# A change to a kernel

A Trainium2 kernel in Tile. Each change is traced through the code before it is run; then its result is given, and at the end why.

## The inputs

From the reference program:

~~~python
D_MODEL = 1024
BATCH = 1
SEQ = 512
DEPTH = 1
N_MEM = 256
GDN_HEADS = 8
GDN_DK = 128
GDN_DV = 128
GDN_KW = GDN_HEADS * GDN_DK
GDN_VW = GDN_HEADS * GDN_DV
SHORT_CONV = 4
CHUNK = 64
CONV_CH = D_MODEL
CONV_WIDTH = 31
XATTN_HEADS = 4
XATTN_HD = D_MODEL // XATTN_HEADS
D_FF = 2816
QKV_W = 2 * GDN_KW + GDN_VW
IN_SIZES = (QKV_W, GDN_VW, GDN_HEADS, GDN_HEADS, 2 * CONV_CH, 2 * D_MODEL)
IN_WIDTH = QKV_W + GDN_VW + 2 * GDN_HEADS + 2 * CONV_CH + 2 * D_MODEL
DN_ALPHA = (2 * DEPTH) ** 0.25
DN_BETA = (8 * DEPTH) ** -0.25
LN_EPS = 1e-5
RMS_EPS = 1e-6
kernel_name = "hybrid_gdn_conformer_deepnorm_block"
_first_inputs = setup_inputs
_narrow_inputs = setup_inputs
~~~

The reference program's inputs, by name, type and shape:

~~~text
x: float32 [1, 512, 1024]
mem: float32 [1, 256, 1024]
ffn1_wg: float32 [1, 1024, 2816]
ffn1_wu: float32 [1, 1024, 2816]
ffn1_wd: float32 [1, 2816, 1024]
ln1_g: float32 [1, 1024]
ln1_b: float32 [1, 1024]
w_in: float32 [1, 1024, 8208]
gdn_conv_qkv: float32 [1, 4, 3072]
gdn_a_log: float32 [1, 8]
gdn_dt_bias: float32 [1, 8]
gdn_norm_g: float32 [1, 128]
w_gdn_out: float32 [1, 1024, 1024]
conv_dw_w: float32 [1, 31, 1024]
conv_dw_b: float32 [1, 1024]
conv_ln_g: float32 [1, 1024]
conv_ln_b: float32 [1, 1024]
w_conv_out: float32 [1, 1024, 1024]
b_conv_out: float32 [1, 1024]
w_mix_out: float32 [1, 1024, 1024]
ln2_g: float32 [1, 1024]
ln2_b: float32 [1, 1024]
w_xq: float32 [1, 1024, 1024]
w_xkv: float32 [1, 1024, 2048]
w_xo: float32 [1, 1024, 1024]
ln3_g: float32 [1, 1024]
ln3_b: float32 [1, 1024]
ffn2_wg: float32 [1, 1024, 2816]
ffn2_wu: float32 [1, 1024, 2816]
ffn2_wd: float32 [1, 2816, 1024]
ln4_g: float32 [1, 1024]
ln4_b: float32 [1, 1024]
~~~

## The kernel

This version passes the check below. Parts that the changes do not touch are left out, as marked.

~~~python
from contextlib import ExitStack, contextmanager
import numpy as np
import concourse.bass as bass
import concourse.tile as tile
from concourse import mybir
F32 = mybir.dt.float32
F32R = mybir.dt.float32r
AF = mybir.ActivationFunctionType
ALU = mybir.AluOpType
AX = mybir.AxisListType
PSUM = bass.MemoryType.PSUM
DRAM = bass.MemoryType.DRAM
P = 128
SEQ = 512
D = 1024
KT = D // P
NT = SEQ // P
DFF = 2816
FT = DFF // P
NMEM = 256
HEADS = 8
XH = 4
CW = 31
PAD = CW - 1
NCHK = SEQ // P
LATE = 20000
PACE = dict(k=(6.6, 1.6, 4.6, 2.8), i=(28, 2, 3, 2, 2.3, 2, 2.5), b=(7.8, 1.25), s=(3.2, 2.1, 2.2, 1.8, 2.4, 2.1, 2.2, 1.5, 1.5, 3), q=(8, 5.5), v=(7.2,))
SLIP = 0
PAIRS = (2, 1)
GLU = 8 - sum(PAIRS)
WB = 4
BANKS = dict(prep=2, inv=1, scan=1)
LN_EPS = 1e-5
RMS_EPS = 1e-6
ALPHA = 2.0 ** 0.25
C_SC = 0
C_DW = C_SC + 96
C_DWB = C_DW + 8 * CW
C_BCO = C_DWB + 8
C_CLG = C_BCO + 8
C_CLB = C_CLG + 8
C_GNG = C_CLB + 8
C_ALOG = C_GNG + 1
C_DTB = C_ALOG + 8
NPAR = C_DTB + 8
K_ID, K_U, K_V, K_ONE, K_M16 = [i * P for i in range(5)]
NCON = 5 * P
def bc(ap, shape):
    return ap.broadcast_to(shape)
def paced(steps, waits):
    for _, w in zip(steps, waits, strict=True):
        yield w
class Agenda:
    def __init__(self):
        self.now, self.jobs = 0, []
    def start(self, chain):
        self._go([self.now, chain])
    def _go(self, job):
        w = next(job[1], None)
        if w is not None:
            job[0] += w
            self.jobs.append(job)
    def step(self):
        due = [j for j in self.jobs if j[0] <= self.now]
        for j in sorted(due, key=lambda j: j[0]):
            self.jobs.remove(j)
            j[0] = max(j[0], self.now - SLIP)
            self._go(j)
    def finish(self):
        while self.jobs:
            self.now = max(self.now, min(j[0] for j in self.jobs))
            self.step()
class Weights:
    def __init__(self, kn, n, depth):
        self.kn, self.n, self.depth = kn, n, depth
        self.made, self.pos, self.tiles, self.places = 0, 0, {}, {}
    def _make(self):
        kn, i = self.kn, self.made
        nc = kn.nc
        w = kn.wp.tile([P, 1024], F32, name=f"w{i}", tag="w", bufs=3)
        pool, th, tl, bufs = self.places.pop(i, (kn.wp, "wh", "wl", WB))
        step = 1024 if pool is kn.wp and i else 512
        for j in range(0, 1024, 1024 if i else 512):
            s = slice(j, j + (1024 if i else 512))
            kn.in_order(nc.sync.dma_start(w[:, s], kn.a["wall"][i, :, s]))
        parts = []
        page = 1024 if pool is kn.wp else 512
        for j in range(0, 1024, step):
            if j % page == 0:
                ph = pool.tile([P, page], F32R, name=f"wh{i}_{j}", tag=th, bufs=bufs)
                pl = pool.tile([P, page], F32R, name=f"wl{i}_{j}", tag=tl, bufs=bufs)
            wh, wl = (t[:, j % page:j % page + step] for t in (ph, pl))
            kn.split(wh, wl, w[:, j:j + step])
            parts.append((wh, wl))
        self.tiles[i] = lambda s, e: tuple(t[:, s % step:(e - 1) % step + 1] for t in parts[s // step])
        self.made += 1
    def place(self, first, n, pool, th, tl, bufs):
        for i in range(self.pos + first, self.pos + first + n):
            assert i >= self.made
            self.places[i] = (pool, th, tl, bufs)
    def fill(self, n):
        while self.made < min(self.n, self.pos + n):
            self._make()
    def next(self):
        self.fill(1 + self.depth)
        t = self.tiles.pop(self.pos)
        self.pos += 1
        return t
class LayerNorm:
    def __init__(self, kn, pool, i, res, scale, eps, dst, to_x):
        self.kn, self.pool, self.eps, self.dst, self.to_x = kn, pool, eps, dst, to_x
        self.scale = scale
        nc = kn.nc
        self.gb = pool.tile([P, 2 * D], F32, name=kn.nm("lngb"), tag="lngb", bufs=1)
        nc.sync.dma_start(self.gb, kn.a[f"ln{i}"])
        self.rows, self.stats = [], []
        for t in range(NT):
            r = pool.tile([P, D], F32, name=kn.nm("row"), tag="row", bufs=NT)
            nc.sync.dma_start(r, res[t * P:(t + 1) * P, :])
            self.rows.append(r)
            self.stats.append(pool.tile([P, 2, 6], F32, name=kn.nm("st"), tag="st", bufs=NT))
    def during(self, t):
        if self.to_x and t >= 2:
            self.to_stream(t - 2)
    def after(self, half, t, ps):
        nc = self.kn.nc
        hs = slice(half * 512, (half + 1) * 512)
        r, st = self.rows[t], self.stats[t]
        nc.vector.scalar_tensor_tensor(r[:, hs], r[:, hs], self.scale, ps, op0=ALU.mult, op1=ALU.add)
        nc.vector.bn_stats(st[:, half], r[:, hs])
        if half:
            self.normalise(t)
    def normalise(self, t):
        nc, r, gb = self.kn.nc, self.rows[t], self.gb
        mv = self.pool.tile([P, 4], F32, name=self.kn.nm("mv"), tag="mv", bufs=NT)
        nc.vector.bn_aggr(mv[:, 0:2], self.stats[t])
        nc.vector.tensor_scalar(mv[:, 2:3], mv[:, 1:2], self.eps, None, op0=ALU.add)
        nc.gpsimd.tensor_tensor(mv[:, 3:4], mv[:, 2:3], self.kn.mh[:, 0:1], op=ALU.pow)
        hs = [slice(0, 512), slice(512, D)]
        for s in hs:
            nc.vector.scalar_tensor_tensor(r[:, s], r[:, s], mv[:, 0:1], gb[:, s], op0=ALU.subtract, op1=ALU.mult)
        for i, s in enumerate(hs):
            nc.vector.scalar_tensor_tensor(r[:, s], r[:, s], mv[:, 3:4], gb[:, D + 512 * i:D + 512 * (i + 1)],
                                           op0=ALU.mult, op1=ALU.add)
            nc.sync.dma_start(self.dst[t * P:(t + 1) * P, s], r[:, s])
    def to_stream(self, t):
        kn, r = self.kn, self.rows[t]
        for hf in range(2):
            tp = kn.gp()
            for c in range(4):
                k = 4 * hf + c
                kn.nc.tensor.transpose(tp[:, c * P:(c + 1) * P], r[:, k * P:(k + 1) * P], kn.ident)
            ks = slice(4 * hf, 4 * hf + 4)
            kn.split(kn.xh[:, t, ks, :], kn.xl[:, t, ks, :], tp.rearrange("p (k t) -> p k t", t=P))
    def rest(self):
        return self.kn.a_four_first({2: lambda: self.to_stream(2), 3: lambda: self.to_stream(3)})
class Keep:
    def __init__(self, kn, hi, lo):
        self.kn, self.hi, self.lo = kn, hi, lo
    def during(self, t):
        pass
    def after(self, half, t, ps):
        s = slice(half * 512, (half + 1) * 512)
        self.kn.split(self.hi[:, t, s], self.lo[:, t, s], ps)
class Kern:
    def __init__(self, nc, tc, ctx, a, nchunks):
        self.nc, self.tc, self.a = nc, tc, a
        self.wp = ctx.enter_context(tc.tile_pool(name="wp", bufs=1))
        self.cp = ctx.enter_context(tc.tile_pool(name="cp", bufs=1))
        self.accp = ctx.enter_context(tc.tile_pool(name="accp", bufs=1, space=PSUM))
        self.dr = ctx.enter_context(tc.tile_pool(name="dr", bufs=1, space=DRAM))
        self.W = Weights(self, nchunks, 2)
        self.n, self.agenda, self.first_loads = 0, None, False
        cp = self.cp
        self.xh = cp.tile([P, NT, KT, P], F32R, name="xh")
        self.xl = cp.tile([P, NT, KT, P], F32R, name="xl")
        self.con = cp.tile([P, NCON], F32, name="con")
        self.par = cp.tile([P, NPAR], F32, name="par")
        self.ident = self.con[:, K_ID:K_ID + P]
        self.mh = cp.tile([P, 8], F32, name="mh")
    def load_consts(self):
        nc = self.nc
        self.in_order(nc.sync.dma_start(self.con, self.a["con"]))
        self.in_order(nc.sync.dma_start(self.par, self.a["par"]))
        self.zs = []
        for i in range(3):
            z = self.dr.tile([8 * (16 * SEQ + 16)], F32, name=f"zs{i}")
            self.in_order(nc.sync.dma_start(z, self.a["zero"]))
            self.zs.append(z)
        nc.vector.memset(self.mh, -0.5)
    def in_order(self, ins):
        if self.first_loads:
            self.tc.keep_in_program_order(ins)
    def nm(self, s):
        self.n += 1
        return f"{s}_{self.n}"
    def psum(self, tag):
        return self.ps.tile([P, 512], F32, name=self.nm(tag), tag=tag, bufs=self.banks[tag])
    def acc(self):
        return self.accp.tile([P, 512], F32, name=self.nm("acc"), tag="acc", bufs=4)
    def gp(self):
        return self.psum("gp")
    @contextmanager
    def psum_pool(self, name, **banks):
        with self.tc.tile_pool(name=name, bufs=1, space=PSUM, reuse_waits="tile") as self.ps:
            self.banks = banks
            yield
    def split(self, hi, lo, src):
        self.nc.scalar.copy(hi, src)
        self.nc.vector.tensor_tensor(lo, src, hi.bitcast(F32), op=ALU.subtract)
    def pcol(self, c, n=1):
        return self.par[:, c:c + n]
    def pin(self, ins, cols):
        if self.agenda:
            self.tc.keep_in_program_order(ins)
            self.agenda.now += max(cols, P) / 2400
    def mm(self, out, **kw):
        self.pin(self.nc.tensor.matmul(out, **kw), out.shape[-1] * (1 if kw["lhsT"].dtype == F32R else 4))
    def transpose4(self, out, src):
        for c in range(4):
            s = slice(c * P, (c + 1) * P)
            self.pin(self.nc.tensor.transpose(out[:, s], src[:, s], self.ident), 2 * P)
    def a_steps(self, ps, w, xh, xl, lo, hi, nk=KT):
        for k in range(nk):
            wh, wl = w(k * P, (k + 1) * P)
            self.mm(ps[:, lo:hi], lhsT=wh, rhs=xh(k, lo, hi), start=(k == 0), stop=False)
            self.mm(ps[:, lo:hi], lhsT=wl, rhs=xh(k, lo, hi), start=False, stop=False)
            self.mm(ps[:, lo:hi], lhsT=wh, rhs=xl(k, lo, hi), start=False, stop=(k == nk - 1))
            yield k
    def a_mm(self, ps, w, xh, xl, lo, hi, mid=None):
        for k in self.a_steps(ps, w, xh, xl, lo, hi):
            if mid and k == KT // 2:
                mid()
    def x_hi(self, k, lo, hi):
        return self.xh[:, lo // P:hi // P, k, :]
    def x_lo(self, k, lo, hi):
        return self.xl[:, lo // P:hi // P, k, :]
    def a_tile(self, xh=None, xl=None, n=SEQ):
        xh, xl = xh or self.x_hi, xl or self.x_lo
        ps = self.acc()
        self.a_mm(ps, self.W.next(), xh, xl, 0, n)
        return ps
    def a_four_first(self, between):
        xh, xl = self.x_hi, self.x_lo
        ws = [self.W.next() for _ in range(4)]
        ps = [self.acc() for _ in range(4)]
        for i, (p, w) in enumerate(zip(ps, ws)):
            self.a_mm(p, w, xh, xl, 0, 256, between.get(i))
        for p, w in zip(ps, ws):
            self.a_mm(p, w, xh, xl, 256, 512)
        return ps
    def b_mm(self, ps, w, k2, th, tl, first, last):
        wh, wl = w(k2 * 512, (k2 + 1) * 512)
        mm = self.nc.tensor.matmul
        mm(ps, lhsT=th, rhs=wh, start=first, stop=False)
        mm(ps, lhsT=th, rhs=wl, start=False, stop=False)
        mm(ps, lhsT=tl, rhs=wh, start=False, stop=last)
    def b_form(self, nk, hi, lo, ln, nt=NT, tail=4, ahead=None):
        nch = nk // 2
        if ahead:
# ... lines 261 to 283 left out
    def ffn(self, i, first, res, dst, to_x):
        nc, tc = self.nc, self.tc
        with self.psum_pool(f"psf{i}", gp=4), tc.tile_pool(name=f"ffn{i}", bufs=1, reuse_waits="tile") as pool:
            if first:
                self.first_loads = True
                for k in range(KT):
                    if k % 2 == 0:
                        xs2 = pool.tile([P, D], F32, name=self.nm("xs"), tag="row", bufs=NT)
# ... lines 292 to 297 left out
            for f in range(FT):
# ... lines 299 to 302 left out
                s = pool.tile([P, SEQ], F32, name=self.nm("s"), tag="s", bufs=2)
                nc.scalar.activation(s, g, AF.Silu)
                nc.vector.tensor_tensor(s, s, u, op=ALU.mult)
                h = pool.tile([P, SEQ], F32R, name=self.nm("hh"), tag="hh", bufs=FT)
                l = pool.tile([P, SEQ], F32R, name=self.nm("hl"), tag="hl", bufs=FT)
# ... lines 308 to 317 left out
    def gating(self, mp, ab):
        nc = self.nc
        absb = mp.tile([16, SEQ], F32, name="absb", tag="ug0", bufs=1)
# ... lines 321 to 326 left out
        def new(s):
            return mp.tile(sh, F32, name=self.nm(s), tag=s, bufs=1)
        av, sp, e, d, s, s2, p = (new(x) for x in ("ga", "gsp", "ge", "gd", "gs", "gs2", "gpl"))
        self.beta, self.eg, self.edec, self.egl, self.g = (new(x) for x in ("beta", "eg", "edec", "egl", "g"))
        V = nc.vector
# ... lines 332 to 344 left out
        ea = mp.tile([P, HEADS], F32, name="ea", tag="ea", bufs=1)
# ... lines 346 to 350 left out
        self.gh, self.gl = (mp.tile(sh, F32R, name=n, tag=n, bufs=1) for n in ("gh", "gl"))
        self.split(self.gh, self.gl, self.g)
        self.later = mp.tile([P, P], F32R, name="later", tag="later", bufs=1)
        nc.scalar.copy(self.later, self.con[:, K_V:K_V + P])
        gf = self.g.rearrange("p c h -> p (c h)")
        cs = self.psum("prep")
# ... lines 357 to 360 left out
    def decay(self, mp, h):
        nc = self.nc
        ps = self.psum("prep")
        for i, (eng, g) in enumerate(((nc.vector, self.gh), (nc.vector, self.gl))):
            ug = mp.tile([P, NCHK, P], F32R, name=self.nm("ug"), tag=f"ug{i}", bufs=1)
# ... lines 366 to 368 left out
        dd = mp.tile([P, SEQ], F32, name=self.nm("dd"), tag="dd", bufs=9)
# ... lines 370 to 373 left out
    def conv4(self, ps, dst, mt):
        nc = self.nc
        w = lambda j: self.pcol(C_SC + 4 * mt + j)
        nc.scalar.activation(dst, ps, AF.Copy, scale=w(3))
        for j in (2, 1, 0):
            o = 3 - j
            nc.vector.scalar_tensor_tensor(dst[:, o:], ps[:, :SEQ - o], w(j), dst[:, o:], op0=ALU.mult, op1=ALU.add)
        nc.scalar.activation(dst, dst, AF.Silu)
    def pool_pin(self, ins):
        if self.agenda:
            self.tc.keep_in_program_order(ins)
    def pool_tt(self, out, x, y, op):
        self.pool_pin(self.nc.gpsimd.tensor_tensor(out, x, y, op=op))
    def rsqrt(self, x):
        self.pool_tt(x, x, self.mh[:, 0:4], ALU.pow)
    def sumsq(self, hp, out, x):
        for c in range(NCHK):
            jk = hp.tile([P, P], F32, name=self.nm("jk"), tag="jk", bufs=2)
            self.nc.scalar.activation(jk, x[:, c * P:(c + 1) * P], AF.Square, accum_out=out[:, c:c + 1])
    def scaled(self, hp, tag, bufs, src, s):
        t = hp.tile([P, SEQ], F32, name=self.nm(tag), tag=tag, bufs=bufs)
        for c in range(NCHK):
            self.nc.scalar.activation(t[:, c * P:(c + 1) * P], src[:, c * P:(c + 1) * P], AF.Copy, scale=s[:, c:c + 1])
        return t
    def head_k(self, hp, h, ps, dd, st):
        nc = self.nc
        sm = lambda s, bufs=4: hp.tile([P, NCHK], F32, name=self.nm(s), tag=s, bufs=bufs)
        kT = hp.tile([P, SEQ], F32, name=self.nm("kT"), tag="kT", bufs=2)
        self.conv4(ps, kT, 8 + h)
        yield
        tk = self.psum("prep")
        self.transpose4(tk, kT)
        rk, skb, skg, skd = sm("rk"), sm("skb"), sm("skg", 6), sm("skd", 6)
        self.sumsq(hp, rk, tk)
        yield
        nc.vector.tensor_scalar(rk, rk, RMS_EPS, None, op0=ALU.add)
        self.rsqrt(rk)
        nc.vector.tensor_tensor(skb, rk, self.beta[:, :, h], op=ALU.mult)
        nc.vector.tensor_tensor(skg, skb, self.eg[:, :, h], op=ALU.mult)
        nc.vector.tensor_tensor(skd, rk, self.edec[:, :, h], op=ALU.mult)
        kb = hp.tile([P, SEQ], F32, name=self.nm("kb"), tag="tmp", bufs=4)
        nc.vector.tensor_tensor(kb.rearrange("p (c d) -> p c d", d=P), tk.rearrange("p (c d) -> p c d", d=P),
                                bc(skb.unsqueeze(2), [P, NCHK, P]), op=ALU.mult)
        ktok = hp.tile([P, SEQ], F32, name=self.nm("ktok"), tag="ktok", bufs=3)
        nc.scalar.copy(ktok, tk)
        st.update(ktok=ktok, skg=skg, skd=skd)
        yield
        tkb = self.psum("prep")
        self.transpose4(tkb, kb)
        kbT = hp.tile([P, SEQ], F32, name=self.nm("kbT"), tag="tmp", bufs=4)
        nc.scalar.copy(kbT, tkb)
        d3 = dd.rearrange("p (c i) -> p c i", i=P)
        self.pool_tt(d3, d3, bc(rk.unsqueeze(2), [P, NCHK, P]), ALU.mult)
        st.update(kT=kT, dd=dd)
        yield
        mps = self.psum("prep")
        for c in range(NCHK):
            s = slice(c * P, (c + 1) * P)
            self.mm(mps[:, s], lhsT=kT[:, s], rhs=kbT[:, s], start=True, stop=True)
        MT = hp.tile([P, SEQ], F32, name=self.nm("MT"), tag="MT", bufs=3)
        nc.vector.tensor_tensor(MT, mps, dd, op=ALU.mult)
        st["MT"] = MT
        self.agenda.start(self.invert_blocks(hp, st))
        bm = hp.tile([P, SEQ], F32, name=self.nm("bm"), tag="bm", bufs=2)
        self.pool_tt(bm.rearrange("p (c i) -> p c i", i=P), MT.rearrange("p (c i) -> p c i", i=P),
                     bc(self.con[:, K_M16:K_M16 + P].unsqueeze(1), [P, NCHK, P]), ALU.mult)
        st["bm"] = bm
    def invert_blocks(self, hp, st):
        nc = self.nc
        B, S, n = 16, SEQ, 32
        blk = hp.tile([n, B, B], F32, name=self.nm("blk"), tag="blk", bufs=2)
        X = hp.tile([n, B, B], F32, name=self.nm("xb"), tag="xb", bufs=2)
        tmp = hp.tile([n, 64], F32, name=self.nm("xt"), tag="xt", bufs=2)
        def diag(sc):
            return sc.rearrange("(b r) -> b r", b=8)[:, 0:B * S].rearrange("b (j s) -> b j s", s=S)
        sc = self.dr.tile([8 * (B * S + B)], F32, name=self.nm("scm"), tag="scm", bufs=2)
        nc.sync.dma_start(sc[0:P * S].rearrange("(p s) -> p s", s=S), st["MT"])
        for c in range(NCHK):
            nc.sync.dma_start(blk[c * 8:c * 8 + 8], diag(sc)[:, :, c * P:c * P + B])
        yield PACE["b"][0]
        self.pool_pin(nc.gpsimd.tensor_scalar(X, blk.rearrange("p j i -> p i j"), -1.0, None, op0=ALU.mult))
        self.pool_pin(nc.gpsimd.memset(X.rearrange("p i j -> p (i j)")[:, 0:B * B:B + 1], 1.0))
        for c in range(1, B - 1):
            if c % 2 == 0:
                yield PACE["b"][1]
            r = B - 1 - c
            tv = tmp[:, 0:r * c].rearrange("p (r m) -> p r m", m=c)
            self.pool_tt(tv, bc(blk[:, c, c + 1:B].unsqueeze(2), [n, r, c]), bc(X[:, c:c + 1, 0:c], [n, r, c]), ALU.mult)
            self.pool_tt(X[:, c + 1:B, 0:c], X[:, c + 1:B, 0:c], tv, ALU.subtract)
        z = self.zs[self.zi % len(self.zs)]
        self.zi += 1
        for c in range(NCHK):
            nc.sync.dma_start(diag(z)[:, :, c * P:c * P + B], X[c * 8:c * 8 + 8])
        st["X"] = hp.tile([P, SEQ], F32, name=self.nm("X"), tag="X", bufs=3)
        nc.sync.dma_start(st["X"], z[0:P * S].rearrange("(p s) -> p s", s=S))
    def invert_rest(self, hp, st):
        nc = self.nc
        mm = self.mm
        yield
        X, MT = st["X"], st["MT"]
        Y = hp.tile([P, SEQ], F32, name=self.nm("Y"), tag="Y", bufs=3)
        nc.vector.transpose(Y, X)
        v3 = lambda x: x.rearrange("p (c i) -> p c i", i=P)
        cs = [slice(c * P, (c + 1) * P) for c in range(NCHK)]
        bm = st["bm"]
        t1 = self.psum("inv")
        for s in cs:
            mm(t1[:, s], lhsT=bm[:, s], rhs=X[:, s], start=True, stop=True)
        t1s = hp.tile([P, SEQ], F32, name=self.nm("t1"), tag="t1", bufs=2)
        nc.scalar.copy(t1s, t1)
        yield
        z = self.psum("inv")
        for s in cs:
            mm(z[:, s], lhsT=Y[:, s], rhs=t1s[:, s], start=True, stop=True)
        nc.vector.tensor_tensor(X, X, z, op=ALU.subtract)
        nc.vector.transpose(Y, X)
        yield
        G = 32
        g = lambda x, c: x[:, c * G:(c + 1) * G]
        t1 = self.psum("inv")
        t1s = hp.tile([P, SEQ], F32, name=self.nm("t1"), tag="t1", bufs=2)
        lows = [(slice(b, b + G), slice(b + G, b + 2 * G)) for b in (0, 2 * G)]
        for up, lo in lows:
            for c in range(NCHK):
                mm(g(t1[lo], c), lhsT=MT[up, c * P + lo.start:c * P + lo.stop], rhs=X[up, c * P + up.start:c * P + up.stop],
                   start=True, stop=True)
        nc.scalar.copy(t1s[lows[0][1], 0:NCHK * G], t1[lows[0][1], 0:NCHK * G])
        nc.scalar.copy(t1s[lows[1][1], 0:NCHK * G], t1[lows[1][1], 0:NCHK * G])
        yield
        z = self.psum("inv")
        zv = z[:, 0:NCHK * G].rearrange("p (c i) -> p c i", i=G)
        up, lo = lows[0]
        for c in range(NCHK):
            mm(g(z[lo], c), lhsT=Y[lo, c * P + lo.start:c * P + lo.stop], rhs=g(t1s[lo], c), start=True, stop=True)
        for u, l in lows:
            for c in range(NCHK):
                mm(g(z[u], c), lhsT=g(t1s[l], c), rhs=Y[l, c * P + l.start:c * P + l.stop], start=True, stop=True)
        nc.scalar.activation(v3(X)[lo, :, up], zv[lo], AF.Copy, scale=-1.0)
        for u, l in lows:
            nc.scalar.activation(v3(Y)[u, :, l], zv[u], AF.Copy, scale=-1.0)
        H = 64
        yield
        t1 = self.psum("inv")
        for c in range(NCHK):
            mm(t1[H:P, c * H:(c + 1) * H], lhsT=MT[0:H, c * P + H:(c + 1) * P], rhs=X[0:H, c * P:c * P + H],
               start=True, stop=True)
        t1s = hp.tile([P, SEQ], F32, name=self.nm("t1"), tag="t1", bufs=2)
        nc.scalar.copy(t1s[H:P, 0:NCHK * H], t1[H:P, 0:NCHK * H])
        yield
        z = self.psum("inv")
        for c in range(NCHK):
            mm(z[0:H, c * H:(c + 1) * H], lhsT=t1s[H:P, c * H:(c + 1) * H], rhs=Y[H:P, c * P + H:(c + 1) * P],
               start=True, stop=True)
        nc.scalar.activation(v3(Y)[0:H, :, H:P], z[0:H, 0:NCHK * H].rearrange("p (c i) -> p c i", i=H), AF.Copy, scale=-1.0)
        yk = self.scaled(hp, "t1", 2, Y, st["skg"])
        yield
        nw = self.psum("inv")
        for s in cs:
            mm(nw[:, s], lhsT=st["ktok"][:, s], rhs=yk[:, s], start=True, stop=True)
        nwT = X
        nc.scalar.activation(nwT, nw, AF.Copy, scale=-1.0)
        nc.vector.tensor_tensor(v3(st["ktok"]), v3(st["ktok"]), bc(st["skd"].unsqueeze(2), [P, NCHK, P]), op=ALU.mult)
        st["Y"], st["nwT"] = Y, nwT
    def head_q(self, hp, h, ps, st):
        nc = self.nc
        qT = hp.tile([P, SEQ], F32, name=self.nm("qT"), tag="qT", bufs=3)
        self.conv4(ps, qT, h)
        yield
        tq = self.psum("prep")
        self.transpose4(tq, qT)
        sq = hp.tile([P, NCHK], F32, name=self.nm("ssq"), tag="ssq", bufs=4)
        self.sumsq(hp, sq, tq)
        nc.vector.tensor_scalar(sq, sq, RMS_EPS, P * RMS_EPS, op0=ALU.add, op1=ALU.mult)
        yield
        aps = self.psum("prep")
        for c in range(NCHK):
            s = slice(c * P, (c + 1) * P)
            self.mm(aps[:, s], lhsT=st["kT"][:, s], rhs=qT[:, s], start=True, stop=True)
        AT = hp.tile([P, SEQ], F32, name=self.nm("AT"), tag="AT", bufs=3)
        nc.vector.tensor_tensor(AT, aps, st["dd"], op=ALU.mult)
        st.update(qT=qT, AT=AT, ssq=sq)
    def head_v(self, hp, h, ps, st):
        vT = hp.tile([P, SEQ], F32, name=self.nm("vT"), tag="tmp", bufs=4)
        self.conv4(ps, vT, 16 + h)
        yield
        tv = self.psum("prep")
        self.transpose4(tv, vT)
        st["vb"] = self.scaled(hp, "vb", 3, tv, self.beta[:, :, h])
    def head_z(self, hp, h, ps, st):
        z = hp.tile([P, SEQ], F32, name=self.nm("z"), tag="z", bufs=3)
        self.nc.scalar.activation(z, ps, AF.Silu)
        st["z"] = z
    def scan(self, mp, hp, h, st, ozs):
        nc = self.nc
        mm = self.mm
        S = None
        o = st["vb"]
        sso = hp.tile([P, NCHK], F32, name=self.nm("sso"), tag="sso", bufs=2)
        for c in range(NCHK):
            s = slice(c * P, (c + 1) * P)
            yield
            ps = self.acc() if c % 2 else self.psum("scan")
            a_v, a_1, a_2, a_s = (ps[:, i * P:(i + 1) * P] for i in range(4))
            mm(a_v, lhsT=st["Y"][:, s], rhs=st["vb"][:, s], start=True, stop=(c == 0))
            if c:
                mm(a_v, lhsT=st["nwT"][:, s], rhs=S, start=False, stop=True)
                mm(a_1, lhsT=st["qT"][:, s], rhs=S, start=True, stop=True)
            vn = hp.tile([P, P], F32, name=self.nm("vn"), tag="vn", bufs=2)
            nc.scalar.copy(vn, a_v)
            if c:
                nc.scalar.activation(o[:, s], a_1, AF.Copy, scale=self.eg[:, c, h:h + 1])
            yield
            if c < NCHK - 1:
                mm(a_s, lhsT=st["ktok"][:, s], rhs=vn, start=True, stop=True)
            mm(a_2, lhsT=st["AT"][:, s], rhs=vn, start=True, stop=True)
            if c < NCHK - 1:
                Sn = hp.tile([P, P], F32, name=self.nm("S"), tag="S", bufs=4)
                if c:
                    nc.vector.scalar_tensor_tensor(Sn, S, self.egl[:, c, h:h + 1], a_s, op0=ALU.mult, op1=ALU.add)
                else:
                    nc.vector.tensor_copy(Sn, a_s)
                S = Sn
            if c:
                nc.vector.tensor_tensor(o[:, s], o[:, s], a_2, op=ALU.add)
            else:
                nc.scalar.copy(o[:, s], a_2)
            jk = hp.tile([P, P], F32, name=self.nm("jk"), tag="jk", bufs=2)
            nc.scalar.activation(jk, o[:, s], AF.Square, accum_out=sso[:, c:c + 1])
        yield
        nc.vector.scalar_tensor_tensor(sso, sso, 1.0 / P, st["ssq"], op0=ALU.mult, op1=ALU.add)
        self.rsqrt(sso)
        v3 = o.rearrange("p (c d) -> p c d", d=P)
        nc.vector.tensor_tensor(v3, v3, bc(sso.unsqueeze(2), [P, NCHK, P]), op=ALU.mult)
        yield
        t = self.psum("scan")
        self.transpose4(t, o)
        oz = mp.tile([P, SEQ], F32, name=self.nm("oz"), tag="dd", bufs=9)
        nc.vector.scalar_tensor_tensor(oz, t, self.pcol(C_GNG), st["z"], op0=ALU.mult, op1=ALU.mult)
        ozs.append(oz)
    def glu(self, mp, m, pl, pg):
        nc = self.nc
        c = mp.tile([P, PAD + SEQ], F32, name=self.nm("c"), tag="c", bufs=8)
        self.pool_pin(nc.gpsimd.memset(c[:, 0:PAD], 0.0))
        nc.scalar.activation(c[:, PAD:], pg, AF.Sigmoid)
        nc.vector.tensor_tensor(c[:, PAD:], c[:, PAD:], pl, op=ALU.mult)
        return c
    def conv31(self, mp, m, c):
        nc = self.nc
        w = lambda j: self.pcol(C_DW + CW * m + j)
        a = mp.tile([P, SEQ], F32, name=self.nm("a31"), tag="a31", bufs=2)
        nc.vector.tensor_scalar(a, c[:, PAD:PAD + SEQ], w(CW - 1), self.pcol(C_DWB + m), op0=ALU.mult, op1=ALU.add)
        for j in range(CW - 2, 0, -1):
            nc.vector.scalar_tensor_tensor(a, c[:, j:j + SEQ], w(j), a, op0=ALU.mult, op1=ALU.add)
        nc.vector.scalar_tensor_tensor(c[:, 0:SEQ], c[:, 0:SEQ], w(0), a, op0=ALU.mult, op1=ALU.add)
    def conv_norm(self, mp, cs, t):
        nc = self.nc
        ts = slice(t * P, (t + 1) * P)
        zn = [mp.tile([P, 512], F32, name=self.nm("zn"), tag="a31", bufs=2) for _ in range(2)]
        st = mp.tile([P, 2, 6], F32, name=self.nm("st"), tag="st", bufs=2)
        mv = mp.tile([P, 4], F32, name=self.nm("mv"), tag="mv", bufs=2)
        tps = []
        for hf in range(2):
            tp = self.psum("prep")
            tps.append(tp)
            for i in range(4):
                nc.tensor.transpose(tp[:, i * P:(i + 1) * P], cs[4 * hf + i][:, ts], self.ident)
            nc.vector.bn_stats(st[:, hf], tp)
        nc.vector.bn_aggr(mv[:, 0:2], st)
        nc.vector.tensor_scalar(mv[:, 2:3], mv[:, 1:2], LN_EPS, None, op0=ALU.add)
        nc.gpsimd.tensor_tensor(mv[:, 3:4], mv[:, 2:3], self.mh[:, 0:1], op=ALU.pow)
        for hf in range(2):
            nc.vector.tensor_scalar(zn[hf], tps[hf], mv[:, 0:1], mv[:, 3:4],
                                    op0=ALU.subtract, op1=ALU.mult)
        yield
        for hf in range(2):
            tp = self.psum(("inv", "scan")[hf])
            for i in range(4):
                nc.tensor.transpose(tp[:, i * P:(i + 1) * P], zn[hf][:, i * P:(i + 1) * P], self.ident)
            for i in range(4):
                k = 4 * hf + i
                nc.scalar.activation(cs[k][:, ts], tp[:, i * P:(i + 1) * P], AF.Silu,
                                     bias=self.pcol(C_CLB + k), scale=self.pcol(C_CLG + k))
    def mixers(self, res, dst):
        nc, tc = self.nc, self.tc
        S = 512
        with tc.tile_pool(name="mix", bufs=1, reuse_waits="tile") as mp, ExitStack() as ctx:
            ctx.enter_context(self.psum_pool("psm", **BANKS))
            cs = []
            def glu(pl, pg):
                m = len(cs)
                cs.append(self.glu(mp, m, pl, pg))
                with tc.high_priority(offset=-LATE):
                    self.conv31(mp, m, cs[m])
            ps = self.first
            for m in range(2):
                glu(ps[2 * m], ps[2 * m + 1])
            self.gating(mp, self.a_tile())
            dds = []
            for m in range(2, GLU):
                if m > 2:
                    while len(dds) < HEADS * (m - 2) // (GLU - 3):
                        dds.append(self.decay(mp, len(dds)))
                glu(self.a_tile(), self.a_tile())
            ozs = []
            with tc.tile_pool(name="heads", bufs=1, reuse_waits="tile") as hp:
                bufs = dict(kT=2, qT=3, ktok=3, MT=3, AT=3, vb=3, X=3, Y=3, tmp=4, z=3, bm=2, t1=2)
                def page(tag, dt=F32):
                    return hp.tile([P, S], dt, name=self.nm("pg"), tag=tag, bufs=bufs[tag])
                early = ["ktok", "X", "MT", "AT"] * 2
                late = ["bm", "t1", "ktok", "X", "MT", "AT", "bm", "t1"]
                hi_tags = ["kT"] * 2 + ["qT"] * 3 + ["z"] * 3
                lo_tags = ["vb"] * 3 + ["Y"] * 3 + ["tmp"] * 2
                def pages(srcs):
                    hi, lo = [], []
                    for s, th, tl in zip(srcs, hi_tags, lo_tags):
                        hi.append(page(th, F32R))
                        lo.append(page(tl, F32R))
                        self.split(hi[-1], lo[-1], s)
                    return hi, lo
                def gate(tag):
                    sg = page(tag)
                    nc.scalar.activation(sg, self.a_tile(), AF.Sigmoid)
                    return sg
                yp = []
                def tile_job(done):
                    ps = self.acc()
                    for k in self.a_steps(ps, self.W.next(), self.x_hi, self.x_lo, 0, SEQ):
                        if k == KT - 1:
                            done(ps)
                        yield
                def gate_done(tag):
                    def done(ps):
                        yp.append(page(tag))
                        nc.scalar.activation(yp[-1], ps, AF.Sigmoid)
                    return done
                sts = [{} for _ in range(HEADS)]
                def on_k(h):
                    def chain(ps):
                        yield from paced(self.head_k(hp, h, ps, dds[h], sts[h]), PACE["k"])
                        yield from paced(self.invert_rest(hp, sts[h]), PACE["i"])
                        yield from paced(self.scan(mp, hp, h, sts[h], ozs), PACE["s"])
                    return lambda ps: agenda.start(chain(ps))
                def on_q(h):
                    return lambda ps: agenda.start(paced(self.head_q(hp, h, ps, sts[h]), PACE["q"]))
                def on_v(h):
                    return lambda ps: agenda.start(paced(self.head_v(hp, h, ps, sts[h]), PACE["v"]))
                self.agenda = agenda = Agenda()
                for p in range(HEADS + 2):
                    if p < HEADS:
                        jobs = [on_k(p), on_q(p), on_v(p)]
                    else:
                        jobs = [gate_done(t) for t in early[4 * (p - HEADS):4 * (p - HEADS) + 4]]
                    for _ in range(PAIRS[p] if p < len(PAIRS) else 0):
                        lin = []
                        jobs[1:1] = [lin.append, lambda ps, lin=lin: glu(lin[0], ps)]
                    if p >= 2:
                        jobs.insert(0, lambda ps, p=p: self.head_z(hp, p - 2, ps, sts[p - 2]))
                    for done in jobs:
                        for _ in tile_job(done):
                            agenda.step()
                agenda.finish()
                self.agenda = None
                oh, ol = pages(ozs)
                for t in range(NT):
                    for _ in self.conv_norm(mp, cs, t):
                        for m in (2 * t, 2 * t + 1):
                            ya = self.a_tile(lambda k, a, b: oh[k][:, a:b], lambda k, a, b: ol[k][:, a:b])
                            nc.vector.tensor_tensor(yp[m], yp[m], ya, op=ALU.mult)
                sgc = [gate(t) for t in late]
                ch, cl = pages([c[:, 0:S] for c in cs])
                yh, yl = [], []
                for m in range(8):
                    yc = self.a_tile(lambda k, a, b: ch[k][:, a:b], lambda k, a, b: cl[k][:, a:b])
                    nc.vector.scalar_tensor_tensor(sgc[m], yc, self.pcol(C_BCO + m), sgc[m], op0=ALU.add, op1=ALU.mult)
                    nc.vector.tensor_tensor(yp[m], yp[m], sgc[m], op=ALU.add)
                    h = mp.tile([P, S], F32R, name=self.nm("yh"), tag="dd", bufs=9)
                    l = mp.tile([P, S], F32R, name=self.nm("yl"), tag="c", bufs=8)
                    self.split(h, l, yp[m])
                    yh.append(h)
                    yl.append(l)
            ctx.close()
            with self.psum_pool("psl", gp=4), tc.tile_pool(name="ln2", bufs=1, reuse_waits="tile") as lp:
                ln = LayerNorm(self, lp, 2, res, ALPHA, LN_EPS, dst, True)
                self.b_form(KT, lambda k: yh[k], lambda k: yl[k], ln)
                self.first = ln.rest()
    def xattn(self, res, dst):
        nc, tc = self.nc, self.tc
        N = NMEM
        with self.psum_pool("psx", gp=4), tc.tile_pool(name="xat", bufs=1, reuse_waits="tile") as xp:
            qh, ql = [], []
            def qsplit(ps):
                h = xp.tile([P, SEQ], F32R, name=self.nm("qh"), tag="qh", bufs=8)
                l = xp.tile([P, SEQ], F32R, name=self.nm("ql"), tag="ql", bufs=8)
                self.split(h, l, ps)
                qh.append(h)
                ql.append(l)
            for ps in self.first:
                qsplit(ps)
            for m in range(4, KT):
                qsplit(self.a_tile())
            mh, ml = [], []
            for i in range(4):
                ms = xp.tile([P, 512], F32, name=self.nm("ms"), tag="ms", bufs=1)
                nc.sync.dma_start(ms, self.a["memT"][i])
                h = xp.tile([P, 512], F32R, name=self.nm("mmh"), tag="mmh", bufs=4)
                l = xp.tile([P, 512], F32R, name=self.nm("mml"), tag="mml", bufs=4)
                self.split(h, l, ms)
                mh.append(h)
                ml.append(l)
            mhk = lambda k: mh[k // 2][:, (k % 2) * N:(k % 2 + 1) * N]
            mlk = lambda k: ml[k // 2][:, (k % 2) * N:(k % 2 + 1) * N]
            kh = xp.tile([P, KT, N], F32R, name="kh")
            kl = xp.tile([P, KT, N], F32R, name="kl")
            for m in range(KT):
                ps = self.a_tile(lambda k, a, b: mhk(k), lambda k, a, b: mlk(k), N)
                self.split(kh[:, m], kl[:, m], ps[:, 0:N])
            vh = xp.tile([P, 2, D], F32R, name="vh")
            vl = xp.tile([P, 2, D], F32R, name="vl")
            mm = nc.tensor.matmul
            pes, oh, ol = {}, [], []
            def scores(hd):
                pes[hd] = []
                for t in range(NT):
                    ts = slice(t * P, (t + 1) * P)
                    sp = self.acc()
                    for kk in range(2):
                        k = 2 * hd + kk
                        mm(sp[:, 0:N], lhsT=qh[k][:, ts], rhs=kh[:, k], start=(kk == 0), stop=False)
                        mm(sp[:, 0:N], lhsT=qh[k][:, ts], rhs=kl[:, k], start=False, stop=False)
                        mm(sp[:, 0:N], lhsT=ql[k][:, ts], rhs=kh[:, k], start=False, stop=(kk == 1))
                    sm = xp.tile([P, 4], F32, name=self.nm("sm"), tag="sm", bufs=8)
                    nc.vector.tensor_reduce(sm[:, 0:1], sp[:, 0:N], axis=AX.X, op=ALU.max)
                    nc.vector.tensor_scalar(sm[:, 1:2], sm[:, 0:1], -1.0 / 16.0, None, op0=ALU.mult)
                    pe = xp.tile([P, N], F32, name=self.nm("pe"), tag="pe", bufs=12)
                    nc.scalar.activation(pe, sp[:, 0:N], AF.Exp, bias=sm[:, 1:2], scale=1.0 / 16.0, accum_out=sm[:, 2:3])
# ... lines 809 to 811 left out
            def transposed(hd):
                out = []
                pT = [self.gp(), self.gp()]
                for t, pe in enumerate(pes[hd]):
                    for mt in range(2):
                        nc.tensor.transpose(pT[mt][:, t * P:(t + 1) * P], pe[:, mt * P:(mt + 1) * P], self.ident)
                for mt in range(2):
                    h = xp.tile([P, SEQ], F32R, name=self.nm("pth"), tag="mmh", bufs=4)
                    l = xp.tile([P, SEQ], F32R, name=self.nm("ptl"), tag="mml", bufs=4)
                    self.split(h, l, pT[mt])
                    out.append((h, l))
                return out
            def values(hd, pt):
                for f in range(2):
# ... lines 826 to 832 left out
                    h = xp.tile([P, SEQ], F32R, name=self.nm("aoh"), tag="qh", bufs=8)
                    l = xp.tile([P, SEQ], F32R, name=self.nm("aol"), tag="ql", bufs=8)
# ... lines 835 to 840 left out
            for hd in range(1, XH + 2):
# ... lines 842 to 845 left out
                if hd >= 2:
                    values(hd - 2, pts[hd - 2])
            ln = LayerNorm(self, xp, 3, res, ALPHA, LN_EPS, dst, True)
            self.b_form(KT, lambda k: oh[k], lambda k: ol[k], ln, ahead=(2, xp, "mmh", "mml", 4))
            self.first = ln.rest()
    def run(self):
        nc = self.nc
        self.zi = 0
        rd = [self.dr.tile([SEQ, D], F32, name=f"res{i}") for i in range(3)]
        self.ffn(1, True, self.a["x"], rd[0], True)
        self.mixers(rd[0], rd[1])
        self.xattn(rd[1], rd[2])
        self.ffn(2, False, rd[2], self.a["out"], False)
def a_chunks(w):
    k, n = w.shape
    return [np.ascontiguousarray(w[:, m * P:(m + 1) * P].reshape(KT, P, P).transpose(1, 0, 2)).reshape(P, 1024)
            for m in range(n // P)]
def b_chunks(w):
    k, n = w.shape
    return [np.ascontiguousarray(w[2 * i * P:2 * (i + 1) * P, h * 512:(h + 1) * 512].reshape(2, P, 512).transpose(1, 0, 2)).reshape(P, 1024)
            for h in range(n // 512) for i in range(k // (2 * P))]
def tiles_of(v, n):
    return np.asarray(v).reshape(n, P).T
def constants():
    con = np.zeros((P, NCON), np.float32)
    i = np.arange(P)
    k, n = i[:, None], i[None, :]
    con[:, K_ID:K_ID + P] = k == n
    con[:, K_U:K_U + P] = k <= n
    con[:, K_V:K_V + P] = k > n
    con[:, K_ONE:K_ONE + P] = 1.0
    con[:, K_M16:K_M16 + P] = (k // 32 == n // 32) & (k // 16 % 2 == 0) & (n // 16 % 2 == 1)
    return con
def lay_out(inp):
    g = {k: np.asarray(v) for k, v in inp.items()}
    w = {k: (v if k in ("x", "mem") else v[0]) for k, v in g.items()}
    chunks = []
    def ffn(n):
        a, b = a_chunks(w[f"ffn{n}_wg"]), a_chunks(w[f"ffn{n}_wu"])
        for p in zip(a, b):
            chunks.extend(p)
        chunks.extend(b_chunks(w[f"ffn{n}_wd"]))
    ffn(1)
    win = w["w_in"]
    qkv, z, ab = win[:, 0:3072], win[:, 3072:4096], win[:, 4096:4112]
    lin, gate, ga, gc = (win[:, 4112 + i * 1024:4112 + (i + 1) * 1024] for i in range(4))
    tq, tz, tl, tg, tga, tgc = (a_chunks(m) for m in (qkv, z, lin, gate, ga, gc))
    tab = a_chunks(np.pad(ab, ((0, 0), (0, P - 16))))
    for m in range(GLU):
        if m == 2:
            chunks.extend(tab)
        chunks.extend((tl[m], tg[m]))
    for p in range(HEADS + 2):
        part = [tq[8 + p], tq[p], tq[16 + p]] if p < HEADS else tga[4 * (p - HEADS):4 * (p - HEADS) + 4]
        m = GLU + sum(PAIRS[:p + 1])
        for i in range(PAIRS[p] if p < len(PAIRS) else 0):
            part[1:1] = [tl[m - 1 - i], tg[m - 1 - i]]
        if p >= 2:
            part.insert(0, tz[p - 2])
        chunks.extend(part)
    chunks.extend(a_chunks(w["w_gdn_out"]))
    chunks.extend(tgc)
    chunks.extend(a_chunks(w["w_conv_out"]))
    chunks.extend(b_chunks(w["w_mix_out"]))
    chunks.extend(a_chunks(w["w_xq"]))
    chunks.extend(a_chunks(w["w_xkv"][:, 0:D]))
    chunks.extend(b_chunks(w["w_xkv"][:, D:2 * D]))
    chunks.extend(b_chunks(w["w_xo"]))
    ffn(2)
    par = np.zeros((P, NPAR), np.float32)
    par[:, C_SC:C_SC + 96] = w["gdn_conv_qkv"].reshape(4, 24, P).transpose(2, 1, 0).reshape(P, 96)
    par[:, C_DW:C_DW + 8 * CW] = w["conv_dw_w"].reshape(CW, 8, P).transpose(2, 1, 0).reshape(P, 8 * CW)
    par[:, C_DWB:C_DWB + 8] = tiles_of(w["conv_dw_b"], 8)
    par[:, C_BCO:C_BCO + 8] = tiles_of(w["b_conv_out"], 8)
    par[:, C_CLG:C_CLG + 8] = tiles_of(w["conv_ln_g"], 8)
    par[:, C_CLB:C_CLB + 8] = tiles_of(w["conv_ln_b"], 8)
    par[:, C_GNG] = w["gdn_norm_g"]
    par[:, C_ALOG:C_ALOG + 8] = w["gdn_a_log"]
    par[:, C_DTB:C_DTB + 8] = w["gdn_dt_bias"]
    x, mem = w["x"][0], w["mem"][0]
    out = {
        "wall": np.stack(chunks),
        "x": np.ascontiguousarray(x),
        "xT": np.ascontiguousarray(x.T.reshape(KT, P, SEQ)),
# ... lines 930 to 937 left out
def kernel(**inputs):
    import concourse.bacc as bacc
    from concourse.bass_utils import run_bass_kernel_spmd
    arrays = lay_out(inputs)
    nc = bacc.Bacc("TRN2", target_bir_lowering=False, num_devices=1)
    a = {n: nc.dram_tensor(n, v.shape, mybir.dt.from_np(v.dtype), kind="ExternalInput").ap() for n, v in arrays.items()}
    a["out"] = nc.dram_tensor("out", (SEQ, D), F32, kind="ExternalOutput").ap()
    with tile.TileContext(nc) as tc, ExitStack() as ctx:
        Kern(nc, tc, ctx, a, arrays["wall"].shape[0]).run()
    r = run_bass_kernel_spmd(nc, [arrays], core_ids=[0])
    return r.results[0]["out"].reshape(1, SEQ, D)
~~~

## The check

Each version is built for the chip and then run in the instruction-level simulator with its race detector on. The run must end, and the outputs must be finite and agree with the reference within bounds. A version can fail by a data race, a semaphore race, a deadlock, NaN or inf, wrong values, a read of memory that it has not written, or a refusal by the build. The simulator fills memory that was never written with NaN and refuses most reads of bytes that still belong to an earlier tile. Tile gives a tile its slot at its first write; tiles of one tag take their slots in the order in which the code first writes them, while other ready work may be reordered; a deadlock over slots is found when the kernel is built.

## Change 1, to the kernel above

~~~diff
--- before.py
+++ after.py
@@ -24,9 +24,10 @@
 PAD = CW - 1
 NCHK = SEQ // P
 LATE = 20000
-PACE = dict(k=(6.6, 1.6, 4.6, 2.8), i=(28, 2, 3, 2, 2.3, 2, 2.5), b=(7.8, 1.25), s=(3.2, 2.1, 2.2, 1.8, 2.4, 2.1, 2.2, 1.5, 1.5, 3), q=(8, 5.5), v=(7.2,))
+PACE = dict(k=(7.5,2,5.4,3.4), i=(28.5,2.6,3.8,2.6,2.8,2.8,3.3), b=(7.8, 1.25), s=(4,2.5,2.6,2.3,2.9,2.6,2.8,2.2,1.9,3.6), q=(8.5, 6.5), v=(8,))
+AFTER = ()
 SLIP = 0
-PAIRS = (2, 1)
+PAIRS = (1, 1, 1)
 GLU = 8 - sum(PAIRS)
 WB = 4
 BANKS = dict(prep=2, inv=1, scan=1)
@@ -563,7 +564,7 @@
         z = hp.tile([P, SEQ], F32, name=self.nm("z"), tag="z", bufs=3)
         self.nc.scalar.activation(z, ps, AF.Silu)
         st["z"] = z
-    def scan(self, mp, hp, h, st, ozs):
+    def scan(self, mp, hp, h, st, ozs, cs):
         nc = self.nc
         mm = self.mm
         S = None
@@ -608,8 +609,13 @@
         t = self.psum("scan")
         self.transpose4(t, o)
         oz = mp.tile([P, SEQ], F32, name=self.nm("oz"), tag="dd", bufs=9)
-        nc.vector.scalar_tensor_tensor(oz, t, self.pcol(C_GNG), st["z"], op0=ALU.mult, op1=ALU.mult)
+        i = nc.vector.scalar_tensor_tensor(oz, t, self.pcol(C_GNG), st["z"], op0=ALU.mult, op1=ALU.mult)
         ozs.append(oz)
+        if h in AFTER:
+            self.tc.keep_in_program_order(i)
+            m = 8 - len(AFTER) + AFTER.index(h)
+            with self.tc.high_priority(offset=-LATE):
+                self.conv31(mp, m, cs[m], True)
     def glu(self, mp, m, pl, pg):
         nc = self.nc
         c = mp.tile([P, PAD + SEQ], F32, name=self.nm("c"), tag="c", bufs=8)
@@ -617,11 +623,13 @@
         nc.scalar.activation(c[:, PAD:], pg, AF.Sigmoid)
         nc.vector.tensor_tensor(c[:, PAD:], c[:, PAD:], pl, op=ALU.mult)
         return c
-    def conv31(self, mp, m, c):
+    def conv31(self, mp, m, c, kept=False):
         nc = self.nc
         w = lambda j: self.pcol(C_DW + CW * m + j)
         a = mp.tile([P, SEQ], F32, name=self.nm("a31"), tag="a31", bufs=2)
-        nc.vector.tensor_scalar(a, c[:, PAD:PAD + SEQ], w(CW - 1), self.pcol(C_DWB + m), op0=ALU.mult, op1=ALU.add)
+        i = nc.vector.tensor_scalar(a, c[:, PAD:PAD + SEQ], w(CW - 1), self.pcol(C_DWB + m), op0=ALU.mult, op1=ALU.add)
+        if kept:
+            self.tc.keep_in_program_order(i)
         for j in range(CW - 2, 0, -1):
             nc.vector.scalar_tensor_tensor(a, c[:, j:j + SEQ], w(j), a, op0=ALU.mult, op1=ALU.add)
         nc.vector.scalar_tensor_tensor(c[:, 0:SEQ], c[:, 0:SEQ], w(0), a, op0=ALU.mult, op1=ALU.add)
@@ -662,8 +670,9 @@
             def glu(pl, pg):
                 m = len(cs)
                 cs.append(self.glu(mp, m, pl, pg))
-                with tc.high_priority(offset=-LATE):
-                    self.conv31(mp, m, cs[m])
+                if m < 8 - len(AFTER):
+                    with tc.high_priority(offset=-LATE):
+                        self.conv31(mp, m, cs[m])
             ps = self.first
             for m in range(2):
                 glu(ps[2 * m], ps[2 * m + 1])
@@ -711,7 +720,7 @@
                     def chain(ps):
                         yield from paced(self.head_k(hp, h, ps, dds[h], sts[h]), PACE["k"])
                         yield from paced(self.invert_rest(hp, sts[h]), PACE["i"])
-                        yield from paced(self.scan(mp, hp, h, sts[h], ozs), PACE["s"])
+                        yield from paced(self.scan(mp, hp, h, sts[h], ozs, cs), PACE["s"])
                     return lambda ps: agenda.start(chain(ps))
                 def on_q(h):
                     return lambda ps: agenda.start(paced(self.head_q(hp, h, ps, sts[h]), PACE["q"]))
@@ -734,12 +743,22 @@
                 agenda.finish()
                 self.agenda = None
                 oh, ol = pages(ozs)
+                sgc = [gate(t) for t in late]
+                gdn = iter(range(8))
+                def gdn_out():
+                    m = next(gdn)
+                    ya = self.a_tile(lambda k, a, b: oh[k][:, a:b], lambda k, a, b: ol[k][:, a:b])
+                    nc.vector.tensor_tensor(yp[m], yp[m], ya, op=ALU.mult)
+                gdn_out()
+                norms = [self.conv_norm(mp, cs, t) for t in range(NT)]
+                next(norms[0])
                 for t in range(NT):
-                    for _ in self.conv_norm(mp, cs, t):
-                        for m in (2 * t, 2 * t + 1):
-                            ya = self.a_tile(lambda k, a, b: oh[k][:, a:b], lambda k, a, b: ol[k][:, a:b])
-                            nc.vector.tensor_tensor(yp[m], yp[m], ya, op=ALU.mult)
-                sgc = [gate(t) for t in late]
+                    gdn_out()
+                    if t + 1 < NT:
+                        next(norms[t + 1])
+                    next(norms[t], None)
+                for _ in range(3):
+                    gdn_out()
                 ch, cl = pages([c[:, 0:S] for c in cs])
                 yh, yl = [], []
                 for m in range(8):
@@ -903,8 +922,8 @@
         if p >= 2:
             part.insert(0, tz[p - 2])
         chunks.extend(part)
+    chunks.extend(tgc)
     chunks.extend(a_chunks(w["w_gdn_out"]))
-    chunks.extend(tgc)
     chunks.extend(a_chunks(w["w_conv_out"]))
     chunks.extend(b_chunks(w["w_mix_out"]))
     chunks.extend(a_chunks(w["w_xq"]))
~~~

### Trace

1. Hunks in order.
 - `PACE` has longer waits, `AFTER = ()` is new, and `PAIRS` goes from `(2, 1)` to `(1, 1, 1)`. This moves where head segments fall in the pinned PE and Pool order, and touches tags `scan`, `inv`, `prep`, `acc` and all `hp` tags.
 - `scan` takes `cs`, with a branch on `h in AFTER`. `conv31` takes `kept`.
 - `glu` in `mixers` guards `conv31` with `m < 8 - len(AFTER)`. `on_k` passes `cs`.
 - The tail of `mixers` changes: the eight `late` gates come first, then `gdn_out` interleaved with four overlapped `conv_norm` generators (tags `a31`, `st`, `mv`, `prep`, `inv`, `scan`).
 - `lay_out` puts `tgc` before `w_gdn_out`.

2. `AFTER` is empty, so `h in AFTER` is never true, `m < 8` holds for every m, and `kept` stays False. `cs` is the list made at the top of `mixers`. These hunks do nothing.

3. Can `zip(..., strict=True)` raise? `head_k` yields 4 times against 4 waits. `invert_rest` yields 7 times against 7. `scan` yields 2*4+2 = 10 times against 10. `head_q` has 2 and 2, `head_v` 1 and 1. No mismatch.

4. Weight order. `GLU` stays 5. The decays reach 8*1//2 = 4 at m=3 and 8 at m=4. For p=0 the jobs are k, lin, glu, q, v, and the chunks are tq[8], tl[5], tg[5], tq[0], tq[16]. For p=1, tl[6] and tg[6]. For p=2 the jobs are z0, k, lin, glu, q, v, and `part` is tz[0], tq[10], tl[7], tg[7], tq[2], tq[18]. At the tail the code consumes 8 gates (`tgc`), then `gdn_out` 1+4+3 = 8 times, then 8 conv-out tiles. The new chunk order is the same, and `next(gdn)` is called exactly 8 times.

5. Slot deadlock in the pinned PE order: for even c, `scan` writes `a_v` into the single `scan` bank, yields, then writes `a_s` and `a_2` into the same tile. If another head first writes a `scan` tile between those halves, PE waits for a release that needs its own later matmuls. Do two scans overlap now? The k0 to k1 distance has shrunk, so this needs numbers.

6. `agenda.now` by hand: 0.64 per k step, 0.427 per `transpose4`, 0.213 per 128-column F32 matmul.
 - k0 is done at 5.12. Its segments run at 12.80, 15.15, 20.91 and 24.53, so `invert_rest` is due at 53.03.
 - k1 is done at 32.85, with segments at 40.53, 42.88, 48.64 and 52.27, inversion due at 80.77.
 - Head 0 inversion runs at 53.76, 56.53, 60.37, 63.36, 67.84, 70.83 and 74.45.
 - Head 0 scan: c0 at 78.51 and 81.92, c1 at 85.76 and 88.32, c2 at 91.52 and 94.93, c3 at 98.35 and 100.69, normalisation at 102.83, final `t = self.psum("scan")` at 106.67.
 - Head 1 inversion runs at 81.07, 84.27, 88.75, 92.16, 96.00, 99.63 and 103.47. Its scan is due at 107.47 and its c0 runs at 107.73.
 The last `scan` tile of head 0 precedes the first of head 1 by about 1 us, so no straddle occurs here.

7. Later heads. k2 is done at 71.89, 39 after k1. From p=3 on a period is four tiles (20.5) plus about 11 to 12 of head work, near 32. A scan takes 23.4 nominal from c0 to `t`, 28.2 with rounding as measured for head 0. The margin there is about 3 us, estimated rather than traced step by step. `finish` advances without rounding, which only shortens waits. No overlap is found.

8. Three-deep tags at a period near 32 (reuse after about 97). `qT` lives up to about 92, `ktok` and `vb` up to about 85, and `AT` under 80. `X` is taken about 35 to 39 after k and last read near 93. `z` for head h is written at p=h+2: z0 at 64.64, before its read at 106.67. `st["X"]` for head 0 is set about 17 to 20 after the MT segment, inside the 28.5 wait. All names exist before use.

9. `acc` has 4 slots. At 85.76 lin2, pg2 and scan c1 are live, and q2 makes four. The releases of lin2 and pg2 are a sigmoid and a multiply with no later PE work; c1 finishes at 88.32, before v2 is first written near 95. No cycle.

10. Tail pages. `late` takes third slots of `ktok`, `X`, `MT`, `AT` and two each of `bm` and `t1`. All head users have ended after `agenda.finish()`, and `early` holds two of each of the first four. `oh` and `ol` use kT, qT, z, vb, Y, tmp. `ch` and `cl` reuse them after all eight `gdn_out` in the code. No tag is over-committed.

11. `a31` has bufs=2, and `next(norms[t + 1])` writes both `zn` tiles of t+1 before `next(norms[t], None)` reads those of t. Is this a cycle? The VectorE write of zn(t+1) waits for the transposes of zn(t). Those need only the `inv` and `scan` banks, not `prep`, and sit behind `self.agenda = None`, so nothing pins them. Other ready work may be reordered, so they can go first. `a_four_first` has the same shape: four `W.next()` with depth 2 make six chunks before the first matmul, against `WB = 4`. Whether a placement in the left-out lines of `b_form` alters that count is not visible, so it is only supporting evidence.

12. The rest of the overlap: tp(t+1) holds both `prep` banks until zn(t+1) is written, which waits only on step 11's transposes. `mv` and `st` have 2 slots, and mv(t) is last read by the zn(t) write. The activation writes `cs[k][:, ts]` for its own t; the transposes of t+1 read other columns, and even a whole-tile dependency would not lead back to the zn(t+1) write.

13. PSUM totals 2+1+1+4 = 8 banks, unchanged, and no SBUF tag grew. Each new operand was already used on the same engine.

14. Weighing. Layout and arithmetic agree. Two risks remain: the ordering of `scan` tiles between heads 0 and 1, closed by 106.67 before 107.73, and the early `zn` writes under `a31` bufs=2. The second is the riskiest new access; it is closed because the transposes in the second part of `conv_norm` are unpinned and use `("inv", "scan")[hf]`. Forecast: the version passes.

Verdict before the run: it passes the check (chance of passing: 82 in 100).

### Result

The version deadlocked.

~~~text
DeadlockException: Deadlock detected!
Tile pg_793_6937 (needed by I-6939, InstTensorCopy from kernel.py::210) is waiting for a slot of tag 'kT' of pool 'heads' (bufs=2); all of that tag's slots are held by kT_646_6012, pg_791_6933.
Tile wh116_0_6343 (needed by I-6345, InstTensorCopy from kernel.py::210) is waiting for a slot of tag 'wh' of pool 'wp' (bufs=4); all of that tag's slots are held by wh112_0_5923, wh113_0_6032, wh114_0_6136, wh115_0_6203.
Tile pg_795_6941 (needed by I-6943, InstTensorCopy from kernel.py::210) is waiting for a slot of tag 'qT' of pool 'heads' (bufs=3); all of that tag's slots are held by qT_517_5293, qT_584_5681, qT_657_6102.
Tile scan_673_6177 (needed by I-6178, InstMatmult from kernel.py::223) is waiting for a slot of tag 'scan' of pool 'psm' (bufs=1); all of that tag's slots are held by scan_671_6164.
Tile w119_6557 (needed by I-6558, InstDMACopy from kernel.py::86) is waiting for a slot of tag 'w' of pool 'wp' (bufs=3); all of that tag's slots are held by w116_6341, w117_6434, w118_6498.
If the tiles on a line above must be live at the same time, raise bufs= for their tag or give some of them another tag.
  line 964, in kernel: with tile.TileContext(nc) as tc, ExitStack() as ctx:
~~~

## Trying a fix

`scan_673` waits for the one `scan` bank, held by `scan_671`; `wh112` is v7's weight. Step 5 named this straddle; step 7 missed it between heads 4 and 5. Recounting `agenda.now`: head 4's c0 runs at 226.13 and its normalisation at 250.88, so its final `t` is due at 254.48. Head 5's last inversion segment runs at 248.32; its c0 is due at 252.32 and runs at 252.80 (`scan_671`, `vn` takes 672). Three k steps later, at 254.93, `t` (`scan_673`) is pinned ahead of head 5's `a_s` and `a_2`, due at 255.30, which must release the bank. The new `PACE` and `PAIRS` spacing set this off. A repair must keep `t` off a bank held across a yield. Every `inv` tile is fully written in one segment and read by no later PE work; more banks do not exist.

~~~diff
--- before.py
+++ after.py
@@ -607,5 +607,5 @@
         nc.vector.tensor_tensor(v3, v3, bc(sso.unsqueeze(2), [P, NCHK, P]), op=ALU.mult)
         yield
-        t = self.psum("scan")
+        t = self.psum("inv")
         self.transpose4(t, o)
         oz = mp.tile([P, SEQ], F32, name=self.nm("oz"), tag="dd", bufs=9)
~~~

`t` no longer needs the bank that head 5's c0 holds, and its four transposes and one VectorE read end its use of `inv` without later PE work. The remaining `scan` holders are c0 and c2; head 4's c2 ends near 243, well before 252.80. Continuing the count, heads 6 and 7 stay clear, and the early gate pages find released slots. PSUM remains 8 banks. The risk left is the reordered tail with two `a31` slots, which the first deadlock may have hidden. Chance of passing: 86 in 100.

The patched version passed the check.

The run confirms that moving `t` to `inv` ends the deadlock and that the overlapped tail builds and passes; it does not test the hand-counted times, and the patched version was not run on a chip. "The remaining `scan` holders are c0 and c2" is too narrow: `conv_norm` also takes `scan`, in the tail. The patch cures the fault and keeps the whole change. `t` now shares `inv` with other heads' inversions. c0 and c2 still hold `scan` across a `yield`, kept apart by spacing alone. "A repair must keep `t` off a bank held across a `yield`" is too strict: an order that puts `t` before the next head's c0, or after that tile's last PE write, would break the same cycle.

## Why change 1 failed

The deciding rule comes from the code and the message: one slot, PE order pinned by `pin`, and a tile kept across a `yield`. Such a tile is safe only if no other tile of its tag is first written before its own last PE write. Before the change the nine waits from c0 to `t` came to 18.8 instead of 23.4, which for the same distance between two scans' starts leaves more room before the next head's c0. No lock kept two scans apart, and whether that total alone protected them is not run.

On a chip. The build stops while the instructions are being ordered, so no program exists and nothing reaches a chip.

The trace in hindsight. Step 5 asked the right question; step 7 closed it wrongly: "The margin there is about 3 us, estimated rather than traced step by step", then "No overlap is found". It took the 28.2 measured on head 0 as every head's length and assumed evenly spaced starts.

The printed code shows otherwise. `j[0] = max(j[0], self.now - SLIP)` with `SLIP = 0` restarts every wait from the moment the segment ran, so each rounding delay is kept. The twelve waits before a scan shift its start, and nine more shift its `t`. Running `Agenda` through the later heads would have shown the pair that the trace missed.

Step 6's margin of about 1 us already warned of this. Step 14 then offered heads 0 and 1 as closure for all eight and ranked the `a31` tail as riskier. The message names no `a31` tile, and the patched version passed with that tail unchanged.

To carry over. When waits that interleave pinned PE work change and a one-slot tag is held across a `yield`, run the agenda for every pair of neighbouring heads, including the previous head's last tile against the next head's first. A margin estimated from one pair does not close the question.
